# Two-stream transformer layers with adaptive modulation, attention mixers and gated feed-forward

A Trainium2 kernel in Tile, and a series of changes to it. Each change is traced through the code, then its result is given.

The kernel keeps two row streams, `X` and `C`, in SBUF and passes them through mixers, attention and feed-forward stages; most large products split their operands into a high and a low F32R part and sum three matmuls in PSUM. Weights stream through the tags `wr`, `wh` and `wl`: a DMA loads, ScalarE rounds, VectorE forms the remainder and TensorE multiplies. The modulation vectors come from the generator `ada`, which `fill` advances step by step between other work; each half chunk takes three steps and two "F" banks, and results go to `mod` or to the DRAM rows `grow`. `need` steps the generator until a chunk is in `done`, and `settle` until no half chunk is open. Semaphores and slots follow from the traced order, and each PSUM pool takes eight banks.

## The inputs

The reference program's inputs, by name, type and shape:

~~~text
x: float32 [1, 256, 1024]
norm_w: float32 [2, 1024]
w_in: float32 [2, 1024, 3380]
w_out: float32 [2, 1024, 1024]
conv_w: float32 [2, 3, 256]
pe_cmp: float32 [2, 32, 64]
w_cmp_k: float32 [2, 2048, 64]
w_cmp_v: float32 [2, 2048, 64]
pool_w: float32 [2, 4, 64, 64]
pool_scale: float32 [2, 256]
final_norm_w: float32 [1024]
c_2: float32 [1, 1024]
ctx_2: float32 [1, 256, 1024]
c_ctx_2: float32 [1024]
ada_w_2: float32 [2, 1024, 9216]
ada_b_2: float32 [2, 9216]
ffn1_w_in_2: float32 [2, 1024, 5632]
ffn1_w_out_2: float32 [2, 2816, 1024]
ffn2_w_in_2: float32 [2, 1024, 5632]
ffn2_w_out_2: float32 [2, 2816, 1024]
even_w_in_2: float32 [1, 1024, 2144]
gla_wg2_f_2: float32 [1, 16, 256]
gla_bg_f_2: float32 [1, 256]
gla_wg2_b_2: float32 [1, 16, 256]
gla_bg_b_2: float32 [1, 256]
gla_norm_g_2: float32 [1, 128]
mla_q_norm_g_2: float32 [1, 384]
mla_kv_norm_g_2: float32 [1, 128]
mla_w_uq_2: float32 [1, 384, 768]
mla_w_ukv_2: float32 [1, 128, 1024]
even_w_out_2: float32 [1, 1024, 1024]
na_w_in_2: float32 [1, 1024, 3072]
na_rpb_2: float32 [1, 16, 15, 31]
na_w_out_2: float32 [1, 1024, 1024]
~~~

## The kernel

This version passes the check below. Parts that the changes do not touch are left out, as marked.

~~~python
import math
from contextlib import ExitStack
import numpy as np
import concourse.bass as bass
import concourse.tile as tile
from concourse import mybir
from concourse.masks import make_identity
from concourse._compat import with_exitstack
F32 = mybir.dt.float32
F32R = mybir.dt.float32r
BF16 = mybir.dt.bfloat16
I32 = mybir.dt.int32
U8 = mybir.dt.uint8
AF = mybir.ActivationFunctionType
OP = mybir.AluOpType
AX = mybir.AxisListType
PSUM = bass.MemoryType.PSUM
P = 128
D = 1024
KD = 8
NFT = 22
EPS = 1e-6
ALPHA = math.sqrt(2.0)
NEG = -1.0e30
MLA_SCALE = 192.0 ** -0.5
_SPLITS = (("a_q", 256), ("a_k", 64), ("a_v", 64), ("a_qi", 256), ("a_ki", 32), ("a_wi", 8), ("a_gate", 256),
# ... lines 27 to 29 left out
_OFF = {}
# ... lines 31 to 37 left out
EV_SPLITS = (("q", 256), ("k", 256), ("v", 512), ("r", 512), ("lf", 16), ("lb", 16), ("cq", 384), ("ckv", 128), ("kr", 64))
_EOFF = {}
# ... lines 40 to 43 left out
def _xs(w, n=512):
    K, N = w.shape
    return w.reshape(K // P, P, N // n, n).transpose(1, 2, 0, 3).reshape(P, -1)
def _ws(w):
    K, N = w.shape
    return w.reshape(K // P, P, N // P, P).transpose(1, 2, 0, 3).reshape(P, -1)
def _cols(v):
    return v.reshape(-1, P).T
def _tables():
    f = np.float32
    def rot(pos, theta, half):
        inv = np.power(f(theta), -np.arange(half, dtype=f) / f(half)).astype(f)
        ang = pos.astype(f)[:, None] * inv[None, :]
        return np.cos(ang).astype(f), np.sin(ang).astype(f)
# ... lines 58 to 60 left out
    def put(name, a):
        b = np.zeros((P, a.shape[1]), f)
        b[:a.shape[0]] = a
        names[name] = (sum(o.shape[1] for o in out), a.shape[1])
        out.append(b)
    for name, half in (("r16", 8), ("r8", 4)):
        c, s = rot(t, 500000.0, half)
# ... lines 68 to 162 left out
NFILL = (6, 6)
LATE = 15
C_NW, C_CONV, C_PS, C_PE = 0, 16, 28, 32
C_BG, C_GN, C_QN, C_KN, C_CC = 64, 68, 69, 72, 73
NCOLS = 89
class Kern:
    def __init__(self, ctx, tc, A, out, stage=None):
# ... lines 170 to 172 left out
        self.cp = ctx.enter_context(tc.tile_pool(name="cp", bufs=1))
        self.wp = ctx.enter_context(tc.tile_pool(name="wp", bufs=3))
        self.sp = ctx.enter_context(tc.tile_pool(name="sp", bufs=4))
        self.dp = ctx.enter_context(tc.tile_pool(name="dp", bufs=1, space=bass.MemoryType.DRAM))
# ... lines 177 to 180 left out
        self.ident = cp.tile([P, P], F32, name="ident")
        make_identity(nc, self.ident)
        self.identb = cp.tile([P, P], BF16, name="identb")
        nc.vector.tensor_copy(self.identb, self.ident)
        self.ones = cp.tile([P, P], F32, name="ones")
        nc.vector.memset(self.ones, 1.0)
        self.cols = cp.tile([P, NCOLS], F32, name="cols")
        nc.scalar.dma_start(self.cols, A["cols"])
        self.tab = cp.tile([P, ntab], F32, name="tab")
        nc.scalar.dma_start(self.tab, A["tab"])
        self.trib = cp.tile([P, P], BF16, name="trib")
        nc.vector.tensor_copy(self.trib, self.T("tri"))
        self.XTH = cp.tile([P, KD, 512], F32R, name="XTH")
        self.XTL = cp.tile([P, KD, 512], F32R, name="XTL")
        self.mod, self.grow = [], []
        for l in range(2):
            self.mod.append(cp.tile([P, 9, KD, 2], F32, name=f"mod{l}"))
            self.grow.append([self.dp.tile([2, D], F32, name=f"g{l}{c}") for c in range(3)])
        self.gens, self.mid, self.done = [], False, set()
        self.alt = 0
        self.nm = 0
    def rows(self, pool):
        self.X = [self.tl(pool, [P, D], f"X{m}") for m in range(2)]
        self.C = [self.tl(pool, [P, D], f"C{m}") for m in range(2)]
    def T(self, name):
        o, w = self.tn[name]
        return self.tab[:, o:o + w]
    def bank(self, tag):
        self.nm += 1
        return self.ps.tile([P, 512], F32, tag=tag, name=f"p{tag}{self.nm}", bufs=self.banks[tag])
    def pA(self):
        return self.bank("A")
    def pB(self):
        return self.bank("B")
    def fill(self, n):
        while n > 0 and self.gens:
            try:
                next(self.gens[0])
                n -= 1
            except StopIteration:
                self.gens.pop(0)
    def settle(self):
        while self.mid:
            self.fill(1)
    def need(self, l, c):
        while (l, c) not in self.done:
            self.fill(1)
    def small(self, shape, tag, dt=F32, bufs=None):
        self.nm += 1
        return self.sp.tile(shape, dt, tag=tag, name=f"{tag}{self.nm}", bufs=bufs)
    def act(self, out, in_, func=AF.Copy, **kw):
        self.nc.scalar.activation(out, in_, func, **kw)
    def copy_any(self, out, in_):
        self.alt ^= 1
        if self.alt:
            self.nc.scalar.activation(out, in_, AF.Copy)
        else:
            self.nc.vector.tensor_copy(out, in_)
    def rsqrt(self, v, n):
# ... lines 240 to 244 left out
        nc.vector.tensor_single_scalar(j[:, :n], vi, 1, op=OP.arith_shift_right)
        nc.vector.tensor_scalar(y[:, :n], j[:, :n], -1.0, float(0x5F3759DF), op0=OP.mult, op1=OP.add)
        yf = y[:, :n].bitcast(F32)
        t = t[:, :n]
        for _ in range(3):
            nc.vector.tensor_mul(t, yf, yf)
            nc.vector.scalar_tensor_tensor(t, t, -0.5, v, op0=OP.mult, op1=OP.mult)
            nc.vector.scalar_tensor_tensor(yf, t, 1.5, yf, op0=OP.add, op1=OP.mult)
        return yf
    def wraw(self, src, off, w):
        self.nm += 1
        raw = self.wp.tile([P, 1024], F32, tag="wr", name=f"wr{self.nm}", bufs=6)
        self.nc.sync.dma_start(raw[:, :w], src[:, off:off + w])
        return raw
    def wload(self, src, off, w):
        nc = self.nc
        raw = self.wraw(src, off, w)
        h = self.wp.tile([P, 1024], F32R, tag="wh", name=f"wh{self.nm}", bufs=3)
        self.act(h[:, :w], raw[:, :w])
        lo = self.wp.tile([P, 1024], F32R, tag="wl", name=f"wl{self.nm}", bufs=3)
        nc.vector.tensor_sub(lo[:, :w], raw[:, :w], h[:, :w].bitcast(F32))
        return h, lo
    def mm3(self, out, lh, ll, rh, rl, start, stop):
        nc = self.nc
        nc.tensor.matmul(out, lh, rh, start=start, stop=False)
        nc.tensor.matmul(out, lh, rl, start=False, stop=False)
        nc.tensor.matmul(out, ll, rh, start=False, stop=stop)
    def split(self, h, lo, src):
        self.act(h, src)
        self.nc.vector.tensor_sub(lo, src, h.bitcast(F32))
# ... lines 275 to 285 left out
    def stack_k(self, H, L, p):
        nc = self.nc
        for r in (slice(0, 64), slice(64, P)):
            self.act(H[r], p)
        for r in (slice(0, 64), slice(64, P)):
            nc.vector.tensor_sub(L[r], p, H[r].bitcast(F32))
    def mm2(self, out, q, kh, kl, start=True, stop=True):
        self.nc.tensor.matmul(out, q, kh, start=start, stop=False)
        self.nc.tensor.matmul(out, q, kl, start=False, stop=stop)
    def xs_steps(self, outs, src, off, n, ntok0, mt, K=8, xh=None, xl=None, k0=0, tag="A"):
        xh = self.XTH if xh is None else xh
# ... lines 297 to 309 left out
    def xs(self, *a, **kw):
        outs = []
        for _ in self.xs_steps(outs, *a, **kw):
            pass
        return outs
    def ws(self, out, h, lo, ts, K=8, xh=None, xl=None, k0=0, n=P):
        xh = self.XTH if xh is None else xh
        xl = self.XTL if xl is None else xl
        for k in range(K):
            self.mm3(out, h[:, k * n:(k + 1) * n], lo[:, k * n:(k + 1) * n], xh[:, k0 + k, ts], xl[:, k0 + k, ts],
                     k == 0, k == K - 1)
    def tr_rows(self, rows, evac, nk=8):
        nc = self.nc
        for kp in range(0, nk, 2):
            pt = self.pB()
            kn = min(2, nk - kp)
            for kk in range(kn):
                for m in range(2):
                    nc.tensor.transpose(pt[:, kk * 256 + m * P:kk * 256 + (m + 1) * P],
                                        rows[m][:, (kp + kk) * P:(kp + kk + 1) * P], self.ident)
            for kk in range(kn):
                evac(kp + kk, pt[:, kk * 256:(kk + 1) * 256])
    def xt_scaled(self, rows, g, t0):
        nc = self.nc
        def ev(k, p):
            h = self.XTH[:, k, t0:t0 + 256]
            lo = self.XTL[:, k, t0:t0 + 256]
            self.act(h, p, AF.Copy, scale=g[:, k:k + 1])
            nc.vector.scalar_tensor_tensor(lo, p, g[:, k:k + 1], h.bitcast(F32), op0=OP.mult, op1=OP.subtract)
        self.tr_rows(rows, ev)
    def xt_mod(self, l, ch, who):
        nc = self.nc
        self.need(l, ch)
        self.need(l, ch + 1)
        mod = self.mod[l]
        rows, t0 = (self.X, self.C)[who], 256 * who
        def ev(k, p):
            sh = mod[:, ch, k, who:who + 1]
            sc = mod[:, ch + 1, k, who:who + 1]
            h = self.XTH[:, k, t0:t0 + 256]
            lo = self.XTL[:, k, t0:t0 + 256]
            tmp = self.small([P, 256], "modt", bufs=3)
            nc.vector.tensor_scalar(tmp, p, sc, sh, op0=OP.mult, op1=OP.add)
            self.act(h, tmp)
            nc.vector.tensor_sub(lo, tmp, h.bitcast(F32))
        self.tr_rows(rows, ev)
    def gate_rows(self, l, j, who, pool):
        self.need(l, 3 * j + 2)
        self.nm += 1
        gb = pool.tile([P, D], F32, tag="gb", name=f"gb{self.nm}", bufs=self.gbn)
        self.nc.gpsimd.dma_start(gb, self.grow[l][j][who:who + 1].to_broadcast([P, D]))
        return gb
    def accum(self, z, n, p, gb, first):
        nc = self.nc
        cs = slice(n * 512, (n + 1) * 512)
        self.nm += 1
        t = self.accp.tile([P, 512], F32, tag="acc", name=f"acc{self.nm}", bufs=2)
        nc.vector.tensor_mul(t, p, gb[:, cs])
        if first:
            nc.vector.scalar_tensor_tensor(z[:, cs], z[:, cs], ALPHA, t, op0=OP.mult, op1=OP.add)
        else:
            nc.vector.tensor_add(z[:, cs], z[:, cs], t)
    def layernorm(self, rows):
        nc = self.nc
        n = len(rows)
        mv = self.small([P, 4, 2], "lnmv")
        for m, z in enumerate(rows):
            st = self.small([P, 2, 6], "lnst")
            for hh in range(2):
                nc.vector.bn_stats(st[:, hh, :], z[:, hh * 512:(hh + 1) * 512])
            nc.vector.bn_aggr(mv[:, m, :], st)
        v = self.small([P, 4], "lnv")
        nc.vector.tensor_scalar_add(v[:, :n], mv[:, :n, 1], EPS)
        y = self.rsqrt(v[:, :n], n)
        for m, z in enumerate(rows):
            nc.vector.tensor_scalar(z, z, mv[:, m, 0:1], y[:, m:m + 1], op0=OP.subtract, op1=OP.mult)
    def sumsq(self, dst, src, w):
        junk = self.small([P, D], "junk", BF16, bufs=1)
        self.act(junk[:, :w], src, AF.Square, accum_out=dst)
    def ada(self, l, chunks, full=False):
        nc = self.nc
        src = self.A["ada"][l]
        for c in chunks:
            for n in range(2):
                md = self.small([64, 512], "md", bufs=1)
                nc.gpsimd.dma_start(md[4:5, :], self.A["adab"][l:l + 1, c * D + n * 512:c * D + (n + 1) * 512])
                self.mid = True
                p = self.bank("F")
                for u in range(4):
                    off = (2 * c + n) * 4096 + u * 1024
                    h, lo = (self.wraw(src, off, 1024), None) if full else self.wload(src, off, 1024)
                    for j in range(2):
                        k = 2 * u + j
                        js = slice(j * 512, (j + 1) * 512)
                        if full:
                            nc.tensor.matmul(p[:4, :], self.cs32[:, k, :], h[:, js], start=k == 0, stop=k == 7)
                        else:
                            nc.tensor.matmul(p[:4, :], self.cs[:, k, :], h[:, js], start=k == 0, stop=False)
                            nc.tensor.matmul(p[:4, :], self.cs[:, k, :], lo[:, js], start=False, stop=k == 7)
                    if u == 1:
                        yield
                self.act(md[:4, :], p[:4, :])
                yield
                pt = self.bank("F")
                if c % 3 == 2:
                    gr = md[32:34, :]
                    nc.tensor.matmul(pt[:2, :], self.T("sel")[:5], md[:5], start=True, stop=True)
                    self.act(gr, pt[:2, :], scale=0.25 if c != 5 else 1.0)
                    nc.gpsimd.dma_start(self.grow[l][c // 3][:, n * 512:(n + 1) * 512], gr)
                else:
                    for k in range(4):
                        nc.tensor.matmul(pt[:, 2 * k:2 * k + 2], md[:5, k * P:(k + 1) * P], self.T("sel")[:5], start=True,
                                         stop=True)
                    o = self.mod[l][:, c, 4 * n:4 * n + 4].rearrange("p k w -> p (k w)")
                    nc.vector.tensor_scalar_add(o, pt[:, :8], 1.0 if c % 3 == 1 else 0.0)
                self.mid = False
                if n:
                    self.done.add((l, c))
                yield
    def ada_in(self):
        nc = self.nc
        c = self.cols[:, C_CC:C_CC + 16]
        t = self.small([P, 16], "adt", bufs=1)
        self.act(t, c, AF.Tanh, scale=0.5)
        s = self.small([P, 16], "ads", bufs=1)
        nc.vector.scalar_tensor_tensor(s, t, 1.0, c, op0=OP.add, op1=OP.mult)
        nc.vector.tensor_scalar_mul(s, s, 0.5)
        self.cs = self.cp.tile([P, KD, 4], F32R, name="cs")
        s3 = s.rearrange("p (k w) -> p k w", w=2)
        nc.vector.tensor_copy(self.cs[:, :, 0:2], s3)
        nc.vector.tensor_sub(self.cs[:, :, 2:4], s3, self.cs[:, :, 0:2].bitcast(F32))
        self.cs32 = self.cp.tile([P, KD, 4], F32, name="cs32")
        nc.vector.memset(self.cs32, 0.0)
        nc.vector.tensor_copy(self.cs32[:, :, 0:2], s3)
    def ffn_in(self, wi, ft, hid, ts, hs, pool, tag):
        nc = self.nc
        N = ts.stop - ts.start
        if N == 256:
            b = self.bank(tag)
            pgu = (b[:, :256], b[:, 256:])
        else:
            pgu = (self.bank(tag), self.bank(tag))
        for j in range(2):
            h, lo = self.wload(wi, (2 * ft + j) * 1024, 1024)
            self.ws(pgu[j], h, lo, ts)
        self.nm += 1
        t = pool.tile([P, N], F32, tag="ft", name=f"ft{self.nm}", bufs=2)
        self.act(t, pgu[0], AF.Tanh, scale=0.5)
        nc.vector.scalar_tensor_tensor(t, t, 1.0, pgu[0], op0=OP.add, op1=OP.mult)
        nc.vector.tensor_mul(t, t, pgu[1])
        self.split(hid[:, 0, hs], hid[:, 1, hs], t)
    def ffn_out(self, wo, n, f0, f1, hid, tiles, tag):
        outs = [self.bank(tag) for _ in tiles]
        for u in range(f0, f1, 2):
            h, lo = self.wload(wo, (n * NFT + u) * 512, 1024)
            for j in range(2):
                ft = u + j
                hh = hid[ft - f0]
                js = slice(j * 512, (j + 1) * 512)
                for (z, gb, c0), o in zip(tiles, outs):
                    s = slice(c0, c0 + P)
                    self.mm3(o, hh[:, 0, s], hh[:, 1, s], h[:, js], lo[:, js], ft == f0, ft == f1 - 1)
            yield
        for (z, gb, c0), o in zip(tiles, outs):
            self.accum(z, n, o, gb, f0 == 0)
    def ffn_one(self, name, l, who, pool, G, tag):
        rows = (self.X, self.C)[who]
        gb = self.gate_rows(l, 0 if name == "f1" else 2, who, pool)
        wi, wo = self.A[name + "i"][l], self.A[name + "o"][l]
        ts = slice(256 * who, 256 * who + 256)
        for f0 in range(0, NFT, G):
            f1 = min(f0 + G, NFT)
            hid = []
            for ft in range(f0, f1):
                self.nm += 1
                hid.append(pool.tile([P, 2, 256], F32R, tag="hid", name=f"hid{self.nm}", bufs=G + 1))
                self.ffn_in(wi, ft, hid[-1], ts, slice(0, 256), pool, tag)
                yield
            for n in range(2):
                yield from self.ffn_out(wo, n, f0, f1, hid, [(z, gb, m * P) for m, z in enumerate(rows)], tag)
        self.layernorm(rows)
    def ffn_two(self, name, l, pool, order, after, fills=0):
        gbs = {}
        wi, wo = self.A[name + "i"][l], self.A[name + "o"][l]
        G, F0 = 8, 3
        for f0 in range(0, NFT, G):
            f1 = min(f0 + G, NFT)
            hid = []
            for ft in range(f0, f1):
                self.nm += 1
                hid.append(pool.tile([P, 2, 512], F32R, tag="hid", name=f"hid{self.nm}", bufs=G + 1))
            if f0 == 0:
                for w in order:
                    ts = slice(256 * w, 256 * w + 256)
                    for ft in range(F0):
                        self.ffn_in(wi, ft, hid[ft], ts, ts, pool, "B")
            for ft in range(f0 if f0 else F0, f1):
                self.ffn_in(wi, ft, hid[ft - f0], slice(0, 512), slice(0, 512), pool, "B")
                self.fill(fills)
            def tiles(w):
                if w not in gbs:
                    gbs[w] = self.gate_rows(l, 0 if name == "f1" else 2, w, pool)
                return [((self.X, self.C)[w][m], gbs[w], 256 * w + m * P) for m in range(2)]
            if f1 < NFT:
                for n in range(2):
                    for _ in self.ffn_out(wo, n, f0, f1, hid, tiles(order[0]) + tiles(order[1]), "A"):
                        self.fill(2 * fills)
            else:
                if fills:
                    self.fill(1000)
                for w in order:
                    for n in range(2):
                        for _ in self.ffn_out(wo, n, f0, f1, hid, tiles(w), "A"):
                            pass
                    self.layernorm((self.X, self.C)[w])
                    after(w)
    def mixer_out(self, src, l, who, pool):
        gb = self.gate_rows(l, 1, who, pool)
        rows = (self.X, self.C)[who]
        for n in range(2):
            outs = self.xs(src, n * 4096, 512, 256 * who, 2)
            for m in range(2):
                self.accum(rows[m], n, outs[m], gb, True)
        self.layernorm(rows)
    def rope(self, v, cos, sin, half, tag):
# ... lines 535 to 538 left out
        t1 = self.tp.tile([P, m, nh, r], F32, tag=tag + "1", name=f"{tag}1_{self.nm}", bufs=1)[:p]
        t2 = self.tp.tile([P, m, nh, r], F32, tag=tag + "2", name=f"{tag}2_{self.nm}", bufs=1)[:p]
        cb = cos[:, :, None, :].to_broadcast([p, m, nh, r])
        for j in range(m):
# ... lines 543 to 548 left out
            nc.vector.tensor_add(v[:, j, :, 0:r], t1[:, j], t2[:, j])
    def softmax(self, src, Pt, G, scale, ssum, clamp=False):
        nc = self.nc
        mx = self.small([P, 16], "smx")
# ... lines 553 to 559 left out
    def silu2(self, out, p, shape):
        self.nm += 1
        t = self.tp.tile(shape, F32, tag="sil", name=f"sil{self.nm}", bufs=2)
        self.act(t, p, AF.Tanh, scale=0.5)
        self.nc.vector.scalar_tensor_tensor(out, t, 1.0, p, op0=OP.add, op1=OP.mult)
    def layer1(self, l, b1):
        nc, A, X = self.nc, self.A, self.X
        src = A["w1"][l]
        ss = self.small([P, 2], "ss")
        for m in range(2):
            self.sumsq(ss[:, m:m + 1], X[m], D)
        nc.vector.tensor_scalar(ss, ss, 1.0 / D, EPS, op0=OP.mult, op1=OP.add)
        y = self.rsqrt(ss, 2)
        xn = []
        for m in range(2):
            r = b1.tile([P, D], F32, tag="t4", name=f"xn{l}{m}", bufs=5)
            nc.vector.tensor_scalar_mul(r, X[m], y[:, m:m + 1])
            xn.append(r)
        self.xt_scaled(xn, self.cols[:, C_NW + 8 * l:C_NW + 8 * l + 8], 0)
        offs = [0, 4000, 8096]
        R0 = b1.tile([P, 2, 512], F32, tag="t4", name=f"R0_{l}", bufs=5)[:, :, :500]
        R1 = b1.tile([P, 2, 512], F32, tag="t4", name=f"R1_{l}", bufs=5)
        R2 = b1.tile([P, 2, 320], F32, tag="R2", name=f"R2_{l}")
# ... lines 583 to 596 left out
        self.act(gt, R0[:, :, 488:500], AF.Tanh, scale=0.5)
        nc.vector.tensor_scalar(gt, gt, 0.5, 0.5, op0=OP.mult, op1=OP.add)
        qiT = b1.tile([P, 2, 256], F32, tag="qiT", name=f"qiT{l}")
        kd = b1.tile([P, 2, 4, P], F32, tag="t4", name=f"kd{l}", bufs=5)
# ... lines 601 to 606 left out
        kiT = b1.tile([P, 256], F32, tag="kiT", name=f"kiT{l}")
        KH = b1.tile([P, 3, 256], F32R, tag="KH", name=f"KH{l}")
        KL = b1.tile([P, 3, 256], F32R, tag="KL", name=f"KL{l}")
        QS = b1.tile([P, 8, 256], F32R, tag="QS", name=f"QS{l}")
        def trp(srcs):
            pt = self.pB()
            for jj, sr in enumerate(srcs):
                for m in range(2):
                    nc.tensor.transpose(pt[:, jj * 256 + m * P:jj * 256 + (m + 1) * P], sr[m], self.ident)
            return pt[:, :256], pt[:, 256:]
# ... lines 617 to 631 left out
        for kv in range(2):
            cw = b1.tile([P, 16, 64], F32, tag="t4", name=f"cw{l}{kv}", bufs=5)
            nc.scalar.dma_start(cw.rearrange("p b c -> p (b c)"), A["cmp"][l, :, kv * 1024:(kv + 1) * 1024])
            dd = b1.tile([P, 2, P], F32, tag="k1", name=f"dd{l}{kv}", bufs=4)
# ... lines 636 to 640 left out
            blk = b1.tile([P, 16, 15], F32, tag="blk", name=f"blk{l}{kv}", bufs=2)
# ... lines 642 to 650 left out
        KV = b1.tile([P, 2, 64], F32, tag="KV", name=f"KV{l}")
        nc.vector.tensor_copy(KV[:15].rearrange("p a b -> p (a b)"), pc[:15, :P])
        self.rope(KV[:15, None, 0:1, :], self.T("rcc")[:15, None, :], self.T("rcs")[:15, None, :], 8, "rpd")
        kcd = b1.tile([16, P], F32, tag="kcd", name=f"kcd{l}")
# ... lines 655 to 657 left out
        kcH = b1.tile([P, 16], F32R, tag="kcH", name=f"kcH{l}")
        kcL = b1.tile([P, 16], F32R, tag="kcL", name=f"kcL{l}")
# ... lines 660 to 665 left out
        for m in range(2):
            nk = P * (m + 1)
            nkt = m + 1
            work = b1.tile([P, 256], F32, tag="work", name=f"work{l}{m}", bufs=2)[:, :nk]
            for h0 in range(4):
# ... lines 671 to 675 left out
                rl = b1.tile([P, 512], F32, tag="rl", name=f"rl{l}{m}{h0}", bufs=2)
# ... lines 677 to 691 left out
            Pt = [b1.tile([P, 4, 256], F32, tag="t4", name=f"P{l}{m}{j}", bufs=5)[:, :, :nk] for j in range(3)]
# ... lines 693 to 726 left out
            O = [self.pA(), self.pA()]
            def oslot(g):
                return O[0][:, g * 64:(g + 1) * 64] if g < 4 else (
                    O[0][:, (g - 8) * 64:(g - 7) * 64] if g >= 12 else O[1][:, (g - 4) * 64:(g - 3) * 64])
            for g0 in range(0, 12, 4 // nkt):
# ... lines 732 to 736 left out
                PT = b1.tile([P, 512], F32, tag="PT", name=f"PT{l}{m}{g0}", bufs=2)
# ... lines 738 to 747 left out
            PT = b1.tile([P, 512], F32, tag="PT", name=f"PTc{l}{m}", bufs=2)
# ... lines 749 to 751 left out
            t = b1.tile([P, 512], F32, tag="rl", name=f"ot{l}{m}", bufs=2)
            oo = b1.tile([P, 512], F32, tag="oo", name=f"oo{l}{m}", bufs=2)
            t2 = b1.tile([P, 256], F32, tag="ot2", name=f"ot2{l}{m}", bufs=1)
# ... lines 755 to 767 left out
        def wtile():
            h, lo = self.wload(src, off + wsi[0] * 1024, 1024)
            wsi[0] += 1
            p = self.bank("F")[:, :256]
            self.ws(p, h, lo, slice(0, 256))
            return p
        sg = b1.tile([P, 4, 256], F32, tag="sg", name=f"sg{l}")
        for j in range(4):
            self.silu2(sg[:, j], wtile(), [P, 256])
        def gated(k, p):
            tmp = self.small([P, 256], "modt", bufs=3)
            nc.vector.tensor_mul(tmp, p, sg[:, k])
            self.split(self.MTH[:, k], self.MTL[:, k], tmp)
        self.MTH, self.MTL = self.XTH[:, :, 0:256], self.XTL[:, :, 0:256]
        u = b1.tile([P, 2, 256], F32, tag="cu", name=f"cu{l}")
        yv = b1.tile([P, 2, 256], F32, tag="cy", name=f"cy{l}")
# ... lines 784 to 794 left out
        for j in range(2):
            self.nm += 1
            s2 = b1.tile([P, 256], F32, tag="s2", name=f"s2_{self.nm}", bufs=2)
# ... lines 798 to 800 left out
        pw = b1.tile([P, 2, P], F32, tag="pw", name=f"pw{l}")
# ... lines 802 to 806 left out
        for j in range(2):
            du = b1.tile([P, 256], F32, tag="k1", name=f"du{l}{j}", bufs=4)
            self.act(du, wtile())
            a = b1.tile([P, 256], F32, tag="k1", name=f"da{l}{j}", bufs=4)
            b = b1.tile([P, 256], F32, tag="k1", name=f"db{l}{j}", bufs=4)
            first = 1 if j == 0 else 4
            def dbl(dst, s, step, r):
                nc.vector.tensor_add(dst[r, step:], s[r, step:], s[r, :256 - step])
                nc.vector.tensor_copy(dst[r, :step], s[r, :step])
# ... lines 816 to 832 left out
            yd = b1.tile([P, 256], F32, tag="yd", name=f"yd{l}{j}", bufs=2)
            nc.vector.tensor_scalar_mul(yd, p[:, :256], self.cols[:, C_PS + 2 * l + j:C_PS + 2 * l + j + 1])
            yds.append(yd)
        for j, yd in enumerate(yds):
            self.nm += 1
            s2 = b1.tile([P, 256], F32, tag="s2", name=f"s2_{self.nm}", bufs=2)
# ... lines 839 to 850 left out
    def final1(self, b1):
        nc, X = self.nc, self.X
        fw = b1.tile([P, D], F32, tag="t4", name="fw", bufs=5)
        nc.scalar.dma_start(fw, self.A["fnw"].to_broadcast([P, D]))
        ss = self.small([P, 2], "ss")
        for m in range(2):
            self.sumsq(ss[:, m:m + 1], X[m], D)
        nc.vector.tensor_scalar(ss, ss, 1.0 / D, EPS, op0=OP.mult, op1=OP.add)
        y = self.rsqrt(ss, 2)
        for m in range(2):
            nc.vector.scalar_tensor_tensor(X[m], X[m], y[:, m:m + 1], fw, op0=OP.mult, op1=OP.mult)
    def tl(self, pool, shape, tag, bufs=1, dt=F32):
        self.nm += 1
        return pool.tile(shape, dt, tag=tag, name=f"{tag}_{self.nm}", bufs=bufs)
    def even_gates(self, pools, pr, wtile, w0):
# ... lines 866 to 881 left out
        def put(i, j, scale):
            p = wtile()
            for st in range(2):
                self.act(self.kq[st][:, i, j * 256:(j + 1) * 256], p[:, st * 256:(st + 1) * 256], scale=scale)
# ... lines 886 to 888 left out
        for d in range(2):
            G = tl(pr, [P, 2, 512], "G")
# ... lines 891 to 903 left out
            for st in range(2):
                B = self.FB[st][:, d * 512:(d + 1) * 512]
# ... lines 906 to 939 left out
    def gla_stream(self, st, g, fills):
# ... lines 941 to 943 left out
        V = self.V[2 * st:2 * st + 2]
        T = slice(256 * st, 256 * st + 256)
        AD = tl(g, [P, 2, 4, P], "AD")
        AO = tl(g, [P, 2, 4, P], "AO")
        def ab(flat, s):
            return flat.rearrange("p (a m b s) -> p a m b s", a=2, b=2, s=s)
        def mm(K, Q, tk, tq, p, c0, par):
            r = slice(64 * par, 64 * par + 64)
            for j in range(2):
                nc.tensor.matmul(p[:, c0 + j * P:c0 + (j + 1) * P], K[r, j * 256 + tk * P:j * 256 + (tk + 1) * P],
                                 Q[r, j * 256 + tq * P:j * 256 + (tq + 1) * P], start=True, stop=True)
        def scores(K, Q, pairs):
            out = []
            for par in range(2):
                p = self.pB()
                for i, (tk, tq) in enumerate(pairs):
                    mm(K, Q, tk, tq, p, 256 * i, par)
                out.append(p)
            return out
        diag, off = ((0, 0), (1, 1)), ((0, 1), (1, 0))
        def base():
            for par, p in enumerate(scores(kq[:, 0], kq[:, 1], diag)):
                nc.vector.tensor_mul(AD[:, par], p.rearrange("p (a n) -> p a n", a=4),
                                     self.ident[:, None, :].to_broadcast([P, 4, P]))
        def level(s):
            KQ = tl(g, [P, 2, 512], "KQ", 2)
# ... lines 970 to 992 left out
        def take(n, s, KQ):
            if s < 128:
                for par, p in enumerate(scores(KQ[:, 0], KQ[:, 1], diag)):
                    nc.vector.copy_predicated(AD[:, par], self.lm[:, n, None, :].to_broadcast([P, 4, P]),
                                              p.rearrange("p (a n) -> p a n", a=4))
            else:
                for par, p in enumerate(scores(KQ[:, 0], KQ[:, 1], off)):
                    self.act(AO[:, :, 2 * par:2 * par + 2], p.rearrange("p (t j n) -> p t j n", t=2, j=2))
        base()
        last = None
        for n, s in enumerate((32, 16, 8, 4, 2, 1, 64, 128)):
            KQ = level(s)
# ... lines 1005 to 1043 left out
        for it in range(2):
# ... lines 1045 to 1048 left out
            for par in range(2):
# ... lines 1050 to 1062 left out
                pp.append(p[:, :256].rearrange("p (j d) -> p j d", j=2))
            nc.vector.tensor_scalar(ss, ss, 1.0 / P, EPS, op0=OP.mult, op1=OP.add)
            y = self.rsqrt(ss, 4)
            for par in range(2):
                nc.vector.tensor_mul(oo.rearrange("p (j a d) -> p a j d", j=2, a=2)[:, par], pp[par],
                                     y[:, 2 * par:2 * par + 2, None].to_broadcast([P, 2, P]))
            orow.append(oo)
            self.fill(fills)
        while self.left:
            self.fill(1)
        def gated(k_, p):
            tmp = self.small([P, 256], "modt", bufs=3)
            nc.vector.scalar_tensor_tensor(tmp, p, self.gn, self.sr[:, k_, T], op0=OP.mult, op1=OP.mult)
            self.split(self.XTH[:, k_, T], self.XTL[:, k_, T], tmp)
        self.tr_rows(orow, gated, nk=4)
    def mla_latents(self, e, g):
# ... lines 1079 to 1084 left out
        for m in range(4):
            self.sumsq(ss[:, m:m + 1], R[m][:, 0:128], 128)
            self.sumsq(ss[:, 4 + m:5 + m], R[m][:, 192:576], 384)
        nc.vector.tensor_scalar(ss[:, :4], ss[:, :4], 1.0 / 128, EPS, op0=OP.mult, op1=OP.add)
        nc.vector.tensor_scalar(ss[:, 4:], ss[:, 4:], 1.0 / 384, EPS, op0=OP.mult, op1=OP.add)
        y = self.rsqrt(ss, 8)
        self.kr = krH, krL = [tl(e, [P, 512], f"kr{i}", dt=F32R) for i in range(2)]
# ... lines 1092 to 1111 left out
    def mla(self, g):
# ... lines 1113 to 1128 left out
        for m in range(4):
            q = tl(g, [P, 512], "aP", 4)[:, :256]
            self.act(q, outs[m][:, :256])
            if m < 2:
                self.rope(q[:, None].rearrange("p m (h w) -> p m h w", w=64), axc[:, m:m + 1], axs[:, m:m + 1], 32, "rpq")
            qs.append(q)
        yield
        mv = [tl(g, [P, 512], f"mv{m}") for m in range(4)]
# ... lines 1137 to 1148 left out
        def first(h, st, kn):
            out = []
            ks, nk = ((slice(0, 512), 512), (slice(256, 512), 256))[st]
            for m in range(2):
                q = slice(256 * st + m * P, 256 * st + (m + 1) * P)
                p = self.pA()[:, :nk]
                nc.tensor.matmul(p, qn[h][:, 0, q], kn[:, 0, ks], start=True, stop=False)
                nc.tensor.matmul(p, qn[h][:, 0, q], kn[:, 1, ks], start=False, stop=False)
                nc.tensor.matmul(p, qn[h][:, 1, q], kn[:, 0, ks], start=False, stop=False)
                self.mm2(p, qr[:, h, q], krH[:, ks], krL[:, ks], start=False)
                out.append(self.attn_p(p, nk, MLA_SCALE, g))
            return h, st, out, nk
        def second(h, st, Ps, nk):
            PT = [self.attn_t(Pt, nk, g, "A") for Pt in Ps]
            o = self.pA()
            kt0 = 2 * st
            for m in range(2):
                for kt in range(nk // P):
                    nc.tensor.matmul(o[:, m * P:(m + 1) * P], mv[kt0 + kt][:, h * P:(h + 1) * P],
                                     PT[m][:, kt * P:(kt + 1) * P], start=kt == 0, stop=kt == nk // P - 1)
            T = slice(256 * st, 256 * st + 256)
            self.split(self.XTH[:, 4 + h, T], self.XTL[:, 4 + h, T], o[:, :256])
        last = None
        for h in range(4):
            kn = tl(g, [P, 2, 512], "kn", 2, F32R)
            p = self.pA()
            self.mm3(p, uh[:, h * P:(h + 1) * P], ul[:, h * P:(h + 1) * P], cH[:, 3], cL[:, 3], True, True)
            self.split(kn[:, 0], kn[:, 1], p)
            for st in (1, 0):
# ... lines 1178 to 1184 left out
    def attn_p(self, p, nk, scale, pool):
        nc = self.nc
        mx = self.small([P, 4], "amx")
        nc.vector.reduce_max(mx[:, 0:1], p, axis=AX.X)
        nc.vector.tensor_scalar_mul(mx[:, 1:2], mx[:, 0:1], -scale)
        self.nm += 1
        Pt = pool.tile([P, 512], F32, tag="aP", name=f"aP{self.nm}", bufs=4)
        self.act(Pt[:, :nk], p, AF.Exp, bias=mx[:, 1:2], scale=scale, accum_out=mx[:, 2:3])
        nc.vector.reciprocal(mx[:, 3:4], mx[:, 2:3])
        nc.vector.tensor_scalar_mul(Pt[:, :nk], Pt[:, :nk], mx[:, 3:4])
        return Pt
    def attn_t(self, Pt, nk, pool, tag):
        nc = self.nc
        pt = self.bank(tag)
        for kt in range(nk // P):
            nc.tensor.transpose(pt[:, kt * P:(kt + 1) * P], Pt[:, kt * P:(kt + 1) * P], self.ident)
        self.nm += 1
        PT = pool.tile([P, 512], F32, tag="aPT", name=f"aPT{self.nm}", bufs=3)
        self.copy_any(PT[:, :nk], pt[:, :nk])
        return PT
    def odd(self, e, order):
        nc, A, tl = self.nc, self.A, self.tl
        src = A["na"]
        V = [tl(e, [P, D], f"nv{m}") for m in range(4)]
        for w in order:
            for n in range(2):
                outs = self.xs(src, 16 * 1024 + n * 4096, 512, 256 * w, 2)
                for m in range(2):
                    self.copy_any(V[2 * w + m][:, n * 512:(n + 1) * 512], outs[m])
        bsrc = A["bias"].rearrange("c (h d k) -> c h d k", h=16, d=7)
        for h2 in range(8):
            h, lo = self.wload(src, h2 * 1024, 1024)
            p = self.pA()[:, :256]
            self.ws(p, h, lo, slice(0, 256))
            QS = [tl(e, [P, 256], f"nq{j}", 2, F32R) for j in range(2)]
            self.stack_q(QS[0], QS[1], p, 0.125)
            h, lo = self.wload(src, (8 + h2) * 1024, 1024)
            p = self.pA()
            self.ws(p, h, lo, slice(0, 512))
            KH = [tl(e, [P, 512], f"nkh{j}", 2, F32R) for j in range(2)]
            KL = [tl(e, [P, 512], f"nkl{j}", 2, F32R) for j in range(2)]
            for j in range(2):
                self.stack_k(KH[j], KL[j], p[64 * j:64 * j + 64])
            if h2 % 2 == 0:
                bt = []
                for m in range(2):
                    b = tl(e, [P, 4, 256], "nb", 4)
                    for rl in range(2):
                        r = 2 * m + rl
                        nc.gpsimd.dma_start(b[64 * rl:64 * rl + 64],
                                            bsrc[:, 2 * h2:2 * h2 + 4, 3 - r:7 - r, :].rearrange("c h d k -> c h (d k)"))
                    bt.append(b)
            o = self.pA()
            for hh in range(2):
                h = 2 * h2 + hh
                r = slice(64 * hh, 64 * hh + 64)
                PTs = []
                for m in range(2):
                    p = self.pB()
                    self.mm2(p, QS[hh][:, m * P:(m + 1) * P], KH[hh], KL[hh])
                    nc.vector.tensor_add(p[:, :256], p[:, :256], bt[m][:, h % 4])
                    PTs.append(self.attn_t(self.attn_p(p, 512, 1.0, e), 512, e, "F"))
                for m in range(2):
                    for kt in range(4):
                        nc.tensor.matmul(o[r, m * P:(m + 1) * P], V[kt][:, h * 64:(h + 1) * 64],
                                         PTs[m][:, kt * P:(kt + 1) * P], start=kt == 0, stop=kt == 3)
            self.MTH, self.MTL = self.NH, self.NL
            self.split(self.NH[:, h2], self.NL[:, h2], o[:, :256])
    def run(self):
# ... lines 1254 to 1256 left out
        save = [self.dp.tile([P, D], F32, name=f"save{i}") for i in range(4)]
        with tc.tile_pool(name="xc", bufs=1) as xc:
# ... lines 1259 to 1264 left out
            with tc.tile_pool(name="ps1", bufs=2, space=PSUM) as ps:
                self.ps, self.banks = ps, {"A": 2, "B": 3, "F": 3}
                with tc.tile_pool(name="b1", bufs=1) as b1:
                    self.tp = b1
                    self.gens = [self.ada(0, range(2))]
                    self.layer1(0, b1)
                    if stage == 1:
                        return self.store()
                    self.layer1(1, b1)
                    self.xt_mod(0, 0, 1)
                    self.final1(b1)
                    if stage == 2:
                        return self.store()
                    self.xt_mod(0, 0, 0)
                    self.settle()
            with tc.tile_pool(name="ps2", bufs=2, space=PSUM) as ps:
                self.ps, self.banks = ps, {"A": 4, "B": 2, "F": 2}
                with tc.tile_pool(name="ff1", bufs=1) as ff:
                    self.accp = ff
                    self.gens = [self.ada(0, range(2, 9))]
                    self.ffn_two("f1", 0, ff, (1, 0), lambda w: self.xt_mod(0, 3, w) if stage > 4 else None, 1)
                    self.fill(1000)
                if stage == 4:
                    return self.store()
            for i, t in enumerate(self.X + self.C):
                nc.gpsimd.dma_start(save[i], t)
        with tc.tile_pool(name="ps3", bufs=2, space=PSUM) as ps:
            self.ps, self.banks = ps, {"A": 4, "B": 3, "F": 1}
            self.even()
        with tc.tile_pool(name="xd", bufs=1) as xc:
# ... lines 1295 to 1297 left out
            with tc.tile_pool(name="ps5", bufs=2, space=PSUM) as ps:
                self.ps, self.banks = ps, {"A": 4, "B": 2, "F": 2}
                with tc.tile_pool(name="mo", bufs=1) as g:
# ... lines 1301 to 1310 left out
                with tc.tile_pool(name="ff2", bufs=1) as ff:
                    self.accp = ff
                    self.ffn_two("f2", 0, ff, (1, 0), lambda w: self.xt_mod(1, 0, w) if stage > 6 else None, 1)
                    if stage == 6:
                        return self.store()
                    self.ffn_two("f1", 1, ff, (1, 0), lambda w: self.xt_mod(1, 3, w) if stage > 7 else None)
                if stage == 7:
                    return self.store()
                with tc.tile_pool(name="nm", bufs=1) as e:
# ... lines 1320 to 1322 left out
                    with tc.tile_pool(name="na", bufs=1) as e2:
                        self.odd(e2, (1, 0))
                    gb = self.gate_rows(1, 1, 0, e)
                    for n in range(2):
                        outs = self.xs(A["nao"], n * 4096, 512, 0, 2, xh=self.NH, xl=self.NL)
                        for m in range(2):
                            self.accum(self.X[m], n, outs[m], gb, True)
                    self.layernorm(self.X)
                if stage == 8:
                    return self.store()
                with tc.tile_pool(name="ff3", bufs=1) as ff:
                    self.accp = ff
                    self.xt_mod(1, 6, 0)
                    for _ in self.ffn_one("f2", 1, 0, ff, 8, "B"):
                        pass
            self.store()
    def even(self):
        tc, nc, A, tl = self.tc, self.nc, self.A, self.tl
        with tc.tile_pool(name="ev", bufs=1) as g:
# ... lines 1342 to 1347 left out
            def wtile():
                h, lo = self.wload(A["ev"], off[0], 1024)
                off[0] += 1024
                p = self.pA()
                self.ws(p, h, lo, slice(0, 512))
                return p
            with tc.tile_pool(name="gc", bufs=1) as gc:
                pools = (g, gc)
                self.V = [tl(pools[m // 2], [P, 512], f"V{m}") for m in range(4)]
                with tc.tile_pool(name="pr", bufs=1) as pr:
# ... lines 1358 to 1362 left out
                    self.left = 2
                    self.gens = [self.even_rest(g, pr, wtile), self.mla_latents(g, pr)]
                    self.gla_stream(1, g, 1)
                    self.fill(1000)
            with tc.tile_pool(name="ml", bufs=1) as ml:
                late = self.ada(1, range(9))
                self.gens = [self.mla(ml), late]
                self.mid = False
                self.gla_stream(0, g, 2)
                while len(self.gens) > 1:
                    self.fill(1)
                self.fill(LATE)
                self.settle()
    def store(self):
        for m in range(2):
            self.nc.sync.dma_start(self.out[m * P:(m + 1) * P, :], self.X[m])
        if self.stage:
            for m in range(2):
                self.nc.sync.dma_start(self.out[(2 + m) * P:(3 + m) * P, :], self.C[m])
@with_exitstack
def tile_block(ctx: ExitStack, tc: tile.TileContext, A, out, stage=None):
    Kern(ctx, tc, A, out, stage).run()
def kernel(**inputs):
    import concourse.bacc as _bacc
    from concourse.bass_utils import run_bass_kernel_spmd as _run
    nc = _bacc.Bacc("TRN2", target_bir_lowering=False, num_devices=1)
    packed = pack(inputs)
    arrays, A = {}, {}
    for name, a in packed.items():
        arrays[f"in_{name}_dram"] = a
        A[name] = nc.dram_tensor(f"in_{name}_dram", a.shape, mybir.dt.from_np(a.dtype), kind="ExternalInput").ap()
    out = nc.dram_tensor("out_0_dram", (256, D), F32, kind="ExternalOutput").ap()
# ... lines 1395 to 1399 left out
~~~

## The check

Each version is built for the chip and then run in the instruction-level simulator with its race detector on. The run must end, and the outputs must be finite and agree with the reference within bounds. A version can fail by a data race (a PSUM bank conflict among them), a semaphore race, a deadlock, NaN or inf, wrong values, a read of memory that it has not written, or a refusal by the build. The simulator fills memory that was never written with NaN and refuses most reads of bytes that still belong to an earlier tile. Tile gives a tile its slot at its first write; tiles of one tag take their slots in the order in which the code first writes them, while other ready work may be reordered; a deadlock over slots is found when the kernel is built.

## Change 1, to the kernel above

~~~diff
--- before.py
+++ after.py
@@ -196,7 +196,7 @@
         for l in range(2):
             self.mod.append(cp.tile([P, 9, KD, 2], F32, name=f"mod{l}"))
             self.grow.append([self.dp.tile([2, D], F32, name=f"g{l}{c}") for c in range(3)])
-        self.gens, self.mid, self.done = [], False, set()
+        self.gens = []
         self.alt = 0
         self.nm = 0
     def rows(self, pool):
@@ -219,12 +219,6 @@
                 n -= 1
             except StopIteration:
                 self.gens.pop(0)
-    def settle(self):
-        while self.mid:
-            self.fill(1)
-    def need(self, l, c):
-        while (l, c) not in self.done:
-            self.fill(1)
     def small(self, shape, tag, dt=F32, bufs=None):
         self.nm += 1
         return self.sp.tile(shape, dt, tag=tag, name=f"{tag}{self.nm}", bufs=bufs)
@@ -253,7 +247,7 @@
         return yf
     def wraw(self, src, off, w):
         self.nm += 1
-        raw = self.wp.tile([P, 1024], F32, tag="wr", name=f"wr{self.nm}", bufs=6)
+        raw = self.wp.tile([P, 1024], F32, tag="wr", name=f"wr{self.nm}", bufs=4)
         self.nc.sync.dma_start(raw[:, :w], src[:, off:off + w])
         return raw
     def wload(self, src, off, w):
@@ -339,8 +333,6 @@
         self.tr_rows(rows, ev)
     def xt_mod(self, l, ch, who):
         nc = self.nc
-        self.need(l, ch)
-        self.need(l, ch + 1)
         mod = self.mod[l]
         rows, t0 = (self.X, self.C)[who], 256 * who
         def ev(k, p):
@@ -354,7 +346,6 @@
             nc.vector.tensor_sub(lo, tmp, h.bitcast(F32))
         self.tr_rows(rows, ev)
     def gate_rows(self, l, j, who, pool):
-        self.need(l, 3 * j + 2)
         self.nm += 1
         gb = pool.tile([P, D], F32, tag="gb", name=f"gb{self.nm}", bufs=self.gbn)
         self.nc.gpsimd.dma_start(gb, self.grow[l][j][who:who + 1].to_broadcast([P, D]))
@@ -393,7 +384,6 @@
             for n in range(2):
                 md = self.small([64, 512], "md", bufs=1)
                 nc.gpsimd.dma_start(md[4:5, :], self.A["adab"][l:l + 1, c * D + n * 512:c * D + (n + 1) * 512])
-                self.mid = True
                 p = self.bank("F")
                 for u in range(4):
                     off = (2 * c + n) * 4096 + u * 1024
@@ -422,9 +412,6 @@
                                          stop=True)
                     o = self.mod[l][:, c, 4 * n:4 * n + 4].rearrange("p k w -> p (k w)")
                     nc.vector.tensor_scalar_add(o, pt[:, :8], 1.0 if c % 3 == 1 else 0.0)
-                self.mid = False
-                if n:
-                    self.done.add((l, c))
                 yield
     def ada_in(self):
         nc = self.nc
@@ -489,7 +476,7 @@
                 yield from self.ffn_out(wo, n, f0, f1, hid, [(z, gb, m * P) for m, z in enumerate(rows)], tag)
         self.layernorm(rows)
     def ffn_two(self, name, l, pool, order, after, fills=0):
-        gbs = {}
+        gbs = {w: self.gate_rows(l, 0 if name == "f1" else 2, w, pool) for w in order}
         wi, wo = self.A[name + "i"][l], self.A[name + "o"][l]
         G, F0 = 8, 3
         for f0 in range(0, NFT, G):
@@ -507,8 +494,6 @@
                 self.ffn_in(wi, ft, hid[ft - f0], slice(0, 512), slice(0, 512), pool, "B")
                 self.fill(fills)
             def tiles(w):
-                if w not in gbs:
-                    gbs[w] = self.gate_rows(l, 0 if name == "f1" else 2, w, pool)
                 return [((self.X, self.C)[w][m], gbs[w], 256 * w + m * P) for m in range(2)]
             if f1 < NFT:
                 for n in range(2):
@@ -1199,7 +1184,7 @@
         for kt in range(nk // P):
             nc.tensor.transpose(pt[:, kt * P:(kt + 1) * P], Pt[:, kt * P:(kt + 1) * P], self.ident)
         self.nm += 1
-        PT = pool.tile([P, 512], F32, tag="aPT", name=f"aPT{self.nm}", bufs=3)
+        PT = pool.tile([P, 512], F32, tag="aPT", name=f"aPT{self.nm}", bufs=2)
         self.copy_any(PT[:, :nk], pt[:, :nk])
         return PT
     def odd(self, e, order):
@@ -1243,7 +1228,7 @@
                     p = self.pB()
                     self.mm2(p, QS[hh][:, m * P:(m + 1) * P], KH[hh], KL[hh])
                     nc.vector.tensor_add(p[:, :256], p[:, :256], bt[m][:, h % 4])
-                    PTs.append(self.attn_t(self.attn_p(p, 512, 1.0, e), 512, e, "F"))
+                    PTs.append(self.attn_t(self.attn_p(p, 512, 1.0, e), 512, e, "B"))
                 for m in range(2):
                     for kt in range(4):
                         nc.tensor.matmul(o[r, m * P:(m + 1) * P], V[kt][:, h * 64:(h + 1) * 64],
@@ -1271,12 +1256,12 @@
                     if stage == 1:
                         return self.store()
                     self.layer1(1, b1)
+                    self.fill(1000)
                     self.xt_mod(0, 0, 1)
                     self.final1(b1)
                     if stage == 2:
                         return self.store()
                     self.xt_mod(0, 0, 0)
-                    self.settle()
             with tc.tile_pool(name="ps2", bufs=2, space=PSUM) as ps:
                 self.ps, self.banks = ps, {"A": 4, "B": 2, "F": 2}
                 with tc.tile_pool(name="ff1", bufs=1) as ff:
@@ -1367,12 +1352,10 @@
             with tc.tile_pool(name="ml", bufs=1) as ml:
                 late = self.ada(1, range(9))
                 self.gens = [self.mla(ml), late]
-                self.mid = False
                 self.gla_stream(0, g, 2)
                 while len(self.gens) > 1:
                     self.fill(1)
                 self.fill(LATE)
-                self.settle()
     def store(self):
         for m in range(2):
             self.nc.sync.dma_start(self.out[m * P:(m + 1) * P, :], self.X[m])
~~~

The change drops the `need`, `settle`, `mid` and `done` bookkeeping, adds one `self.fill(1000)` after `layer1`, builds `gbs` at the head of `ffn_two`, trims `wr` and `aPT`, and moves `odd`'s transposes to "B". Two things are to be checked: whether `grow[0][0]` is written before `gate_rows` reads it, and whether `late` holds no open "F" bank when `ps3` closes.

`grow[0][0]` is written by chunk 2 of `ada(0, range(2, 9))`, which `run` places in `gens` just before `ffn_two("f1", 0, ...)`. The new `gbs` line calls `gate_rows` with none of that chunk's six steps taken, so its DMA reads DRAM never written. That NaN could appear only in simulation, after the build.

A half chunk of `ada` is three steps. The `fill` that finds `mla` ended pops it without lowering `n` and steps `late` once; `self.fill(LATE)` adds 15. Since 16 = 5 x 3 + 1, `late` stops at the yield under `if u == 1`, with `p` half summed and the only `md` slot held.

`ps5` takes 4 + 2 + 2 = 8 banks, all of PSUM, so its first sums wait for `p`. `mixer_out` stalls: its `gb` stays held, and three `wh` and four `wr` slots stay full. The `u == 2` and `u == 3` loads that would finish `p` are traced later, in `ffn_two("f2", 0, ...)`, behind those in both tags. The build deadlocks.

Verdict: it deadlocks.

Result: the version deadlocked.

~~~text
DeadlockException: Deadlock detected!
Tile gb1191_9691 (needed by I-9692, InstDMACopy from kernel.py::351) is waiting for a slot of tag 'gb' of pool 'mo' (bufs=1); all of that tag's slots are held by gb1155_9450.
Tile md1279_10579 (needed by I-10580, InstDMACopy from kernel.py::386) is waiting for a slot of tag 'md' of pool 'sp' (bufs=1); all of that tag's slots are held by md1147_9407.
Tile wh1161_9510 (needed by I-9511, InstActivation from kernel.py::226) is waiting for a slot of tag 'wh' of pool 'wp' (bufs=3); all of that tag's slots are held by wh1158_9456, wh1159_9474, wh1160_9492.
Tile wr1169_9588 (needed by I-9589, InstDMACopy from kernel.py::251) is waiting for a slot of tag 'wr' of pool 'wp' (bufs=4); all of that tag's slots are held by wr1161_9508, wr1166_9534, wr1167_9552, wr1168_9570.
[cut]
~~~

## Change 2, to the kernel above

~~~diff
--- before.py
+++ after.py
@@ -253,7 +253,7 @@
         return yf
     def wraw(self, src, off, w):
         self.nm += 1
-        raw = self.wp.tile([P, 1024], F32, tag="wr", name=f"wr{self.nm}", bufs=6)
+        raw = self.wp.tile([P, 1024], F32, tag="wr", name=f"wr{self.nm}", bufs=4)
         self.nc.sync.dma_start(raw[:, :w], src[:, off:off + w])
         return raw
     def wload(self, src, off, w):
@@ -489,7 +489,7 @@
                 yield from self.ffn_out(wo, n, f0, f1, hid, [(z, gb, m * P) for m, z in enumerate(rows)], tag)
         self.layernorm(rows)
     def ffn_two(self, name, l, pool, order, after, fills=0):
-        gbs = {}
+        gbs = {w: self.gate_rows(l, 0 if name == "f1" else 2, w, pool) for w in order}
         wi, wo = self.A[name + "i"][l], self.A[name + "o"][l]
         G, F0 = 8, 3
         for f0 in range(0, NFT, G):
@@ -507,8 +507,6 @@
                 self.ffn_in(wi, ft, hid[ft - f0], slice(0, 512), slice(0, 512), pool, "B")
                 self.fill(fills)
             def tiles(w):
-                if w not in gbs:
-                    gbs[w] = self.gate_rows(l, 0 if name == "f1" else 2, w, pool)
                 return [((self.X, self.C)[w][m], gbs[w], 256 * w + m * P) for m in range(2)]
             if f1 < NFT:
                 for n in range(2):
@@ -1199,7 +1197,7 @@
         for kt in range(nk // P):
             nc.tensor.transpose(pt[:, kt * P:(kt + 1) * P], Pt[:, kt * P:(kt + 1) * P], self.ident)
         self.nm += 1
-        PT = pool.tile([P, 512], F32, tag="aPT", name=f"aPT{self.nm}", bufs=3)
+        PT = pool.tile([P, 512], F32, tag="aPT", name=f"aPT{self.nm}", bufs=2)
         self.copy_any(PT[:, :nk], pt[:, :nk])
         return PT
     def odd(self, e, order):
@@ -1243,7 +1241,7 @@
                     p = self.pB()
                     self.mm2(p, QS[hh][:, m * P:(m + 1) * P], KH[hh], KL[hh])
                     nc.vector.tensor_add(p[:, :256], p[:, :256], bt[m][:, h % 4])
-                    PTs.append(self.attn_t(self.attn_p(p, 512, 1.0, e), 512, e, "F"))
+                    PTs.append(self.attn_t(self.attn_p(p, 512, 1.0, e), 512, e, "B"))
                 for m in range(2):
                     for kt in range(4):
                         nc.tensor.matmul(o[r, m * P:(m + 1) * P], V[kt][:, h * 64:(h + 1) * 64],
~~~

The change fetches both gate tiles at the head of `ffn_two`, cuts `wr` to four slots and `aPT` to two, and moves the `attn_t` transposes of `odd` from "F" to "B". Two things are to be checked: whether each early `gate_rows` DMA follows all writes of its `grow` row, and whether scores and transposes in `odd` can share two "B" banks with two `aPT` slots.

`gate_rows` begins with `self.need(l, 3 * j + 2)`, which calls `fill(1)` until the chunk is in `done`. `ada` adds it under `if n:`, after tracing the DMAs of both halves into `grow`, so each `gb` DMA is traced behind both writes and is ordered after them. For `f1` of layer 0 this takes chunk 2's six steps from `ada(0, range(2, 9))`, already in `gens`. Both gates were live together in `tiles(order[0]) + tiles(order[1])`, so earlier fetches need no further slot.

In `odd`, tag "B" sees score, transpose, score, transpose per head. A score's last reader is the `AF.Exp` activation, ahead of its transposes; `copy_any` frees a transpose bank. Each new tile needs only the release of the one two before, so two banks suffice. The two `PT` tiles are freed by the `o` matmuls, which write an "A" bank and take nothing more from "B"; `second` also holds two. A `wr` slot is free after its `tensor_sub`, so four slots only shorten prefetch.

Verdict: it passes the check.

Result: the version passed the check.

## Change 3, on top of change 2

~~~diff
--- before.py
+++ after.py
@@ -489,7 +489,7 @@
                 yield from self.ffn_out(wo, n, f0, f1, hid, [(z, gb, m * P) for m, z in enumerate(rows)], tag)
         self.layernorm(rows)
     def ffn_two(self, name, l, pool, order, after, fills=0):
-        gbs = {w: self.gate_rows(l, 0 if name == "f1" else 2, w, pool) for w in order}
+        gbs = {}
         wi, wo = self.A[name + "i"][l], self.A[name + "o"][l]
         G, F0 = 8, 3
         for f0 in range(0, NFT, G):
@@ -507,6 +507,8 @@
                 self.ffn_in(wi, ft, hid[ft - f0], slice(0, 512), slice(0, 512), pool, "B")
                 self.fill(fills)
             def tiles(w):
+                if w not in gbs:
+                    gbs[w] = self.gate_rows(l, 0 if name == "f1" else 2, w, pool)
                 return [((self.X, self.C)[w][m], gbs[w], 256 * w + m * P) for m in range(2)]
             if f1 < NFT:
                 for n in range(2):
@@ -1365,12 +1367,10 @@
             with tc.tile_pool(name="ml", bufs=1) as ml:
                 late = self.ada(1, range(9))
                 self.gens = [self.mla(ml), late]
-                self.mid = False
                 self.gla_stream(0, g, 2)
                 while len(self.gens) > 1:
                     self.fill(1)
                 self.fill(LATE)
-                self.settle()
     def store(self):
         for m in range(2):
             self.nc.sync.dma_start(self.out[m * P:(m + 1) * P, :], self.X[m])
~~~

The change returns the gate fetch in `ffn_two` to first use inside `tiles`, and removes the reset of `self.mid` and the closing `self.settle()` from `even`. Two things are to be checked: whether `late`, after `self.fill(LATE)`, stops where no "F" tile of `ps3` is still to be used, and whether `gate_rows`, called from `tiles`, reads `grow` only after both halves are written.

A half chunk in `ada` is three steps. `while len(self.gens) > 1` runs `mla` out, and the `fill(1)` that finds it ended pops it with `n` still 1 and steps `late` once. With `LATE = 15` that makes 16 = 5 x 3 + 1, so `late` rests after `u == 1`. Its `p`, the "F" bank of `ps3`, awaits eight matmuls and the copy, and the single `md` slot is held.

The Trainium skill (PSUM — Partial Sum Buffer) gives 8 banks, and `ps5` takes 4 + 2 + 2, so its sums wait for `p`. `mixer_out` stalls: its `gb` stays held, its weights keep three `wh` slots, and unconverted loads keep four `wr` slots. `late` resumes only at `self.fill(fills)` in `ffn_two("f2", 0, ...)`, its loads behind those in both tags. The circle is closed.

`gate_rows` keeps `need`: five fills precede `tiles`, `need` takes the sixth step, and `grow[0][0]` is whole.

Verdict: it deadlocks.

Result: the version deadlocked.

~~~text
DeadlockException: Deadlock detected!
Tile gb1191_9691 (needed by I-9692, InstDMACopy from kernel.py::360) is waiting for a slot of tag 'gb' of pool 'mo' (bufs=1); all of that tag's slots are held by gb1155_9450.
Tile md1277_10575 (needed by I-10576, InstDMACopy from kernel.py::395) is waiting for a slot of tag 'md' of pool 'sp' (bufs=1); all of that tag's slots are held by md1147_9407.
Tile wh1161_9510 (needed by I-9511, InstActivation from kernel.py::232) is waiting for a slot of tag 'wh' of pool 'wp' (bufs=3); all of that tag's slots are held by wh1158_9456, wh1159_9474, wh1160_9492.
Tile wr1169_9588 (needed by I-9589, InstDMACopy from kernel.py::257) is waiting for a slot of tag 'wr' of pool 'wp' (bufs=4); all of that tag's slots are held by wr1161_9508, wr1166_9534, wr1167_9552, wr1168_9570.
[cut]
~~~

## Change 4, to the kernel above

~~~diff
--- before.py
+++ after.py
@@ -513,10 +513,8 @@
             if f1 < NFT:
                 for n in range(2):
                     for _ in self.ffn_out(wo, n, f0, f1, hid, tiles(order[0]) + tiles(order[1]), "A"):
-                        self.fill(2 * fills)
+                        pass
             else:
-                if fills:
-                    self.fill(1000)
                 for w in order:
                     for n in range(2):
                         for _ in self.ffn_out(wo, n, f0, f1, hid, tiles(w), "A"):
@@ -1199,7 +1197,7 @@
         for kt in range(nk // P):
             nc.tensor.transpose(pt[:, kt * P:(kt + 1) * P], Pt[:, kt * P:(kt + 1) * P], self.ident)
         self.nm += 1
-        PT = pool.tile([P, 512], F32, tag="aPT", name=f"aPT{self.nm}", bufs=3)
+        PT = pool.tile([P, 512], F32, tag="aPT", name=f"aPT{self.nm}", bufs=2)
         self.copy_any(PT[:, :nk], pt[:, :nk])
         return PT
     def odd(self, e, order):
~~~

The change removes the `self.fill` calls around `ffn_out` in `ffn_two`, so `ada` advances there only during `ffn_in` and through `need`, and cuts `aPT` to two slots. Two things are to be checked: whether every `mod` and `grow` chunk is written before `xt_mod` or `gate_rows` reads it, and whether `odd` can take its "F" banks while `ada` is suspended between steps.

`xt_mod` and `gate_rows` begin with `need`, which steps `ada` until the chunk is in `done`, set after the second half's last write. In `ffn_two("f1", 0, ...)` five fills precede `tiles`, and `need` takes the sixth step, which ends chunk 2. With 8 + 6 more, 20 steps precede `xt_mod(0, 3, w)`; chunks 3 and 4 end at step 18. The `self.fill(1000)` still in `run` ends chunk 8 before `ps2` closes.

For layer 1, `settle` brings the 1 + 15 steps of `late` to 18, and `f2` adds 5 + 8 + 6 = 19. At 37 = 12 x 3 + 1, one `p` is open in the two "F" banks of `ps5`. `attn_t` holds a bank only until `copy_any`, so the other bank serves `odd`, which waits for nothing of `late`. Two `aPT` slots hold a head's two `PT` tiles until the `o` matmuls, which write an "A" bank; `second` also holds two. `need` in `xt_mod(1, 6, 0)` and `ffn_one` then finishes `late` while `ps5` is open.

Verdict: it passes the check.

Result: the version passed the check.

## Change 5, on top of change 2

~~~diff
--- before.py
+++ after.py
@@ -339,8 +339,6 @@
         self.tr_rows(rows, ev)
     def xt_mod(self, l, ch, who):
         nc = self.nc
-        self.need(l, ch)
-        self.need(l, ch + 1)
         mod = self.mod[l]
         rows, t0 = (self.X, self.C)[who], 256 * who
         def ev(k, p):
@@ -354,7 +352,6 @@
             nc.vector.tensor_sub(lo, tmp, h.bitcast(F32))
         self.tr_rows(rows, ev)
     def gate_rows(self, l, j, who, pool):
-        self.need(l, 3 * j + 2)
         self.nm += 1
         gb = pool.tile([P, D], F32, tag="gb", name=f"gb{self.nm}", bufs=self.gbn)
         self.nc.gpsimd.dma_start(gb, self.grow[l][j][who:who + 1].to_broadcast([P, D]))
@@ -489,7 +486,7 @@
                 yield from self.ffn_out(wo, n, f0, f1, hid, [(z, gb, m * P) for m, z in enumerate(rows)], tag)
         self.layernorm(rows)
     def ffn_two(self, name, l, pool, order, after, fills=0):
-        gbs = {w: self.gate_rows(l, 0 if name == "f1" else 2, w, pool) for w in order}
+        gbs = {}
         wi, wo = self.A[name + "i"][l], self.A[name + "o"][l]
         G, F0 = 8, 3
         for f0 in range(0, NFT, G):
@@ -507,6 +504,8 @@
                 self.ffn_in(wi, ft, hid[ft - f0], slice(0, 512), slice(0, 512), pool, "B")
                 self.fill(fills)
             def tiles(w):
+                if w not in gbs:
+                    gbs[w] = self.gate_rows(l, 0 if name == "f1" else 2, w, pool)
                 return [((self.X, self.C)[w][m], gbs[w], 256 * w + m * P) for m in range(2)]
             if f1 < NFT:
                 for n in range(2):
~~~

The change removes the `need` calls from `xt_mod` and `gate_rows`, and moves the gate fetch in `ffn_two` back to first use inside `tiles`. Two things are to be checked: whether the fills before the first `tiles` call carry `ada` past both writes of `grow[0][0]`, and whether `mod[0]` chunks 0 and 1 are complete when `xt_mod(0, 0, 1)` reads them.

`ada(0, range(2, 9))` enters `gens` unstarted under `ps2`. Chunk 2, which fills `grow[0][0]`, takes six steps: columns 0 to 511 are stored in step 3, columns 512 to 1023 in step 6. In `ffn_two` the first `F0` = 3 feed-forward tiles run without `fill`; then `ft` goes from 3 to 7, and `self.fill(fills)` gives five steps. The arguments `tiles(order[0]) + tiles(order[1])` are evaluated before `ffn_out` starts, so both `gate_rows` DMAs are traced with step 6 outstanding. No `need` supplies it, and the first `self.fill(2 * fills)` comes after them.

The broadcast to `[P, D]` therefore reads 512 of 1024 columns that nothing has written, which the simulator holds as NaN. The write in step 6 is ordered behind this read.

Chunks 0 and 1 of `mod[0]` take 12 steps of `ada(0, range(2))`, the sum of `NFILL = (6, 6)`. The unwritten half of `grow[0][0]` decides without them.

Verdict: it produces NaN or inf.

Result: the version produced NaN or inf.

~~~text
NonfiniteError: g00_84 has 65536 nan elements, 50%
~~~
